# A change to a kernel

A Trainium2 kernel in Tile for eight cores. Each change is traced through the code before it is run; then its result is given, and at the end why.

## The reference

~~~python
import math
import jax, jax.numpy as jnp
from jax import lax
import numpy as np
D_MODEL = 1024
BATCH = 1
SEQ = 2048
DEPTH = 1
CHUNK = 64
Q_BLOCK = 128
HEAD_DIM = 64
D_MIX = D_MODEL
A_HEADS = 8
A_WIDTH = A_HEADS * HEAD_DIM
A_KV_DIM = HEAD_DIM
IDX_HEADS = 4
IDX_DIM = 64
TOPK_MAX = 256
B_HEADS = 8
B_KV_HEADS = 2
B_GROUP = B_HEADS // B_KV_HEADS
B_WIDTH = B_HEADS * HEAD_DIM
WINDOW = 128
WIN_CHUNKS = WINDOW // CHUNK
N_ALIBI = A_HEADS + B_HEADS
ALPHA = (2 * DEPTH) ** 0.25
BETA = (8 * DEPTH) ** -0.25
LN_EPS = 1e-5
SPLITS = (A_WIDTH, A_KV_DIM, A_KV_DIM, A_WIDTH, IDX_HEADS * IDX_DIM, IDX_DIM, IDX_HEADS,
          B_WIDTH, B_KV_HEADS * HEAD_DIM, B_KV_HEADS * HEAD_DIM, B_WIDTH)
IN_COLS = sum(SPLITS)
V_SLICES = (2, 9)
kernel_name = "hybrid_dsa_swa_sink_deepnorm"
def alibi_slopes(n):
    return np.array([2.0 ** (-8.0 * (i + 1) / n) for i in range(n)], dtype=np.float32)
def layer_norm(x, g, b):
    xf = x.astype(jnp.float32)
    mu = jnp.mean(xf, axis=-1, keepdims=True)
    var = jnp.mean(jnp.square(xf - mu), axis=-1, keepdims=True)
    y = (xf - mu) * lax.rsqrt(var + LN_EPS)
    return (y * g.astype(jnp.float32) + b.astype(jnp.float32)).astype(x.dtype)
def sparse_indexed_attention(qa, ka, va, qi, ki, wi, slopes):
    bn, L, _ = qa.shape
    k_top = min(TOPK_MAX, L // 4)
    n_blk = L // Q_BLOCK
    q_b = qa.reshape(bn, n_blk, Q_BLOCK, A_HEADS, HEAD_DIM).transpose(1, 0, 2, 3, 4)
    qi_b = qi.reshape(bn, n_blk, Q_BLOCK, IDX_HEADS, IDX_DIM).transpose(1, 0, 2, 3, 4)
    w_b = wi.reshape(bn, n_blk, Q_BLOCK, IDX_HEADS).transpose(1, 0, 2, 3)
    key_chunk = jnp.arange(L) // CHUNK
    idx_scale = IDX_HEADS ** -0.5 * IDX_DIM ** -0.5
    attn_scale = HEAD_DIM ** -0.5
    slopes = jnp.asarray(slopes)
    def one_block(args):
        blk, q_blk, qi_blk, w_blk = args
        t = blk * Q_BLOCK + jnp.arange(Q_BLOCK)
        t_chunk = t // CHUNK
        dots = jnp.einsum('bqhd,bsd->bqhs', qi_blk, ki).astype(jnp.float32)
        score = jnp.einsum('bqh,bqhs->bqs', w_blk.astype(jnp.float32) * idx_scale,
                           jax.nn.relu(dots))
        visible = key_chunk[None, :] <= t_chunk[:, None]
        score = jnp.where(visible[None], score, -jnp.inf)
        _, idx = lax.top_k(score, k_top)
        k_sel = jax.vmap(lambda kk, ii: kk[ii])(ka, idx)
        v_sel = jax.vmap(lambda vv, ii: vv[ii])(va, idx)
        logits = jnp.einsum('bqhd,bqkd->bqhk', q_blk, k_sel).astype(jnp.float32) * attn_scale
        dist = jnp.abs(t[None, :, None] - idx).astype(jnp.float32)
        logits = logits - slopes[None, None, :, None] * dist[:, :, None, :]
        valid = (idx // CHUNK) <= t_chunk[None, :, None]
        logits = jnp.where(valid[:, :, None, :], logits, -jnp.inf)
        p = jax.nn.softmax(logits, axis=-1).astype(v_sel.dtype)
        return jnp.einsum('bqhk,bqkd->bqhd', p, v_sel)
    out = lax.map(one_block, (jnp.arange(n_blk), q_b, qi_b, w_b))
    return out.transpose(1, 0, 2, 3, 4).reshape(bn, L, A_WIDTH)
def sink_window_attention(qb, kb, vb, sinks, slopes):
    bn, L, _ = qb.shape
    nc = L // CHUNK
    q = qb.reshape(bn, nc, CHUNK, B_KV_HEADS, B_GROUP, HEAD_DIM)
    k = kb.reshape(bn, nc, CHUNK, B_KV_HEADS, HEAD_DIM)
    v = vb.reshape(bn, nc, CHUNK, B_KV_HEADS, HEAD_DIM)
    pad = ((0, 0), (WIN_CHUNKS - 1, 0), (0, 0), (0, 0), (0, 0))
    kp = jnp.pad(k, pad)
    vp = jnp.pad(v, pad)
    k_band = jnp.concatenate([kp[:, j:j + nc] for j in range(WIN_CHUNKS)], axis=2)
    v_band = jnp.concatenate([vp[:, j:j + nc] for j in range(WIN_CHUNKS)], axis=2)
    logits = jnp.einsum('bcqkgd,bcskd->bckgqs', q, k_band).astype(jnp.float32) * HEAD_DIM ** -0.5
    chunk_ids = jnp.arange(nc)[:, None]
    q_pos = chunk_ids * CHUNK + jnp.arange(CHUNK)[None, :]
    k_pos = (chunk_ids - (WIN_CHUNKS - 1)) * CHUNK + jnp.arange(WINDOW)[None, :]
    dist = jnp.abs(q_pos[:, :, None] - k_pos[:, None, :]).astype(jnp.float32)
    sl = jnp.asarray(slopes).reshape(B_KV_HEADS, B_GROUP)
    logits = logits - sl[None, None, :, :, None, None] * dist[None, :, None, None, :, :]
    valid = k_pos >= 0
    logits = jnp.where(valid[None, :, None, None, None, :], logits, -jnp.inf)
    sink = jnp.broadcast_to(sinks.astype(jnp.float32).reshape(1, 1, B_KV_HEADS, B_GROUP, 1, 1),
                            logits.shape[:-1] + (1,))
    p = jax.nn.softmax(jnp.concatenate([logits, sink], axis=-1), axis=-1)[..., :-1]
    out = jnp.einsum('bckgqs,bcskd->bcqkgd', p.astype(v_band.dtype), v_band)
    return out.reshape(bn, L, B_WIDTH)
def hybrid_mixer(x, w_in, w_out, sinks):
    proj = jnp.einsum('bld,dc->blc', x, w_in)
    offsets = [int(o) for o in np.cumsum(SPLITS)[:-1]]
    qa, ka, va, ga, qi, ki, wi, qb, kb, vb, gb = jnp.split(proj, offsets, axis=-1)
    slopes = alibi_slopes(N_ALIBI)
    ya = sparse_indexed_attention(qa, ka, va, qi, ki, wi, slopes[0::2])
    yb = sink_window_attention(qb, kb, vb, sinks, slopes[1::2])
    y = jnp.concatenate([ya * jax.nn.silu(ga), yb * jax.nn.silu(gb)], axis=-1)
    return jnp.einsum('blc,cd->bld', y, w_out)
def setup_float32(seed: int = 0) -> dict:
    key = jax.random.key(0)
    k_x, k_in, k_out, k_sink, k_g, k_b = jax.random.split(key, 6)
    x = jax.random.normal(k_x, (BATCH, SEQ, D_MODEL), jnp.float32)
    col_scale = np.concatenate([np.full((s,), BETA if i in V_SLICES else 1.0, np.float32)
                                for i, s in enumerate(SPLITS)])
    w_in = (jax.random.normal(k_in, (DEPTH, D_MODEL, IN_COLS), jnp.float32)
            * (D_MODEL ** -0.5) * jnp.asarray(col_scale))
    w_out = jax.random.normal(k_out, (DEPTH, D_MIX, D_MODEL), jnp.float32) * (D_MIX ** -0.5) * BETA
    sinks = jax.random.normal(k_sink, (DEPTH, B_HEADS), jnp.float32) * 0.5
    ln_g = 1.0 + 0.02 * jax.random.normal(k_g, (DEPTH, D_MODEL), jnp.float32)
    ln_b = 0.02 * jax.random.normal(k_b, (DEPTH, D_MODEL), jnp.float32)
    return {"x": x, "w_in": w_in, "w_out": w_out, "sinks": sinks, "ln_g": ln_g, "ln_b": ln_b}
def reference_float32(x, w_in, w_out, sinks, ln_g, ln_b):
    for layer in range(DEPTH):
        y = hybrid_mixer(x, w_in[layer], w_out[layer], sinks[layer])
        x = layer_norm(ALPHA * x + y, ln_g[layer], ln_b[layer])
    return x
_drawn_inputs = setup_float32
def setup_float32(seed=0):
    import zlib
    import numpy as np
    out = dict(_drawn_inputs(seed))
    spreads = {}
    factors = {}
    for name, (base, spread) in spreads.items():
        noise = np.random.default_rng([zlib.crc32(name.encode()), seed]).standard_normal(out[name].shape)
        drawn = base * np.exp(spread * noise) if base else spread * noise
        out[name] = __import__('jax').numpy.asarray(drawn.astype(out[name].dtype))
    for name, factor in factors.items():
        out[name] = (out[name] * factor).astype(out[name].dtype)
    return out
def setup_inputs():
    return {k: jnp.asarray(v).astype(jnp.bfloat16) for k, v in setup_float32(0).items()}
def reference(**inputs):
    out = reference_float32(**{k: v.astype(jnp.float32) for k, v in inputs.items()})
    return jax.tree.map(lambda v: v.astype(jnp.bfloat16), out)
~~~

## The kernel

This version passes the check below. Parts that the changes do not touch are left out, as marked.

~~~python
import math
from statistics import NormalDist
import numpy as np
import ml_dtypes
import concourse.bass as bass
import concourse.tile as tile
from concourse import mybir
from concourse.kernels.custom_comms.mesh import tile_mesh_einops_device
from concourse.libnrt import PhysicalAddress, get_dma_mask_from_physical
from concourse.replica_groups import logical_to_physical_core_id
BF = mybir.dt.bfloat16
F32 = mybir.dt.float32
ACTF = mybir.ActivationFunctionType
ALU = mybir.AluOpType
AX = mybir.AxisListType
# ... lines 16 to 21 stand in the diff
SLOPES = np.array([2.0 ** (-8.0 * (i + 1) / 16) for i in range(16)], dtype=np.float32)
SLA, SLB = SLOPES[0::2], SLOPES[1::2]
ALPHA = float(2 ** 0.25)
NEG = -1e30
def input_shard_spec():
    return {}
def split3(v):
    h = v.astype(bf)
    m = (v - h.astype(np.float32)).astype(bf)
    l = (v - h.astype(np.float32) - m.astype(np.float32)).astype(bf)
    return h, m, l
def host_consts():
    ident = np.eye(128, dtype=np.float32)
    perm = np.zeros((128, 128), np.float32)
# ... lines 36 to 41 left out
    T, j = q // 128, q % 128
# ... lines 43 to 45 left out
    alq = np.zeros((8, 8, 8, 256), np.float32)
# ... lines 47 to 51 left out
        th = tt.astype(bf)
        alq[r, 6] = th.astype(np.float32)
        alq[r, 7] = tt - th.astype(np.float32)
    s = np.arange(2048)
    alk = np.zeros((8, 2048), np.float32)
# ... lines 57 to 59 left out
    e2 = np.zeros((8, 128, 8, 2, 8), np.float32)
    sl = np.arange(128)
# ... lines 62 to 67 left out
    eb = np.zeros((8, 128, 2, 4, 8), np.float32)
    for r in range(8):
        for i in range(8):
            d = np.abs(64 + 8 * r + i - sl)
            for hh in range(8):
                eb[r, :, hh // 4, hh % 4, i] = np.exp(-SLB[hh] * d)
    vis = np.zeros((128, 16), np.float32)
# ... lines 75 to 93 stand in the diff
    dgm = np.zeros((72, 128), np.float32)
    dgm[0, 64:] = -1e4
    tsel = np.zeros((128, 128), np.float32)
    tsel[0:2] = EPSZ
    sm = np.tile(np.array([1, -1, 0, 1, 2, 3, 4, 5, 6, 7, 8], np.float32)[None], (128, 1))
    return dict(ident=ident.astype(bf), perm=perm.astype(bf), pal=pal.reshape(128, 256).astype(bf),
                alq=alq.reshape(8, 8, 2048).astype(bf), alk=alk.astype(bf),
                e2=e2.reshape(8, 128, 128).astype(bf), eb=eb.reshape(8, 128, 64).astype(bf),
                vis=vis, tab=tab.reshape(128, 16), tie=tie.astype(bf), tsel=tsel.astype(bf), dgm=dgm.astype(bf), sm=sm)
def kernel(tc, ins, outs):
    nc = tc.nc
    C = {k: nc.inline_tensor(v, name="cst_" + k) for k, v in host_consts().items()}
    x, w_in, w_out = ins["x"][0], ins["w_in"][0], ins["w_out"][0]
    out = outs[0][0]
    ov = out.rearrange("(t c r i) d -> t c i r d", t=2, c=16, r=8, i=8)
    SYNC = mybir.DependencyInfo(mybir.DependencyClass.Sync, mybir.DependencyReason.DATA)
    with (
        tc.sbuf_pool(name="pers", bufs=1) as P,
        tc.sbuf_pool(name="work", bufs=2) as W,
        tc.sbuf_pool(name="work1", bufs=1) as W1,
        tc.psum_pool(name="psa", bufs=2) as PSA,
        tc.psum_pool(name="psl", bufs=2) as PSL,
# ... lines 116 to 122 stand in the diff
            return PSL.tile([128, 2, 512], F32, name="pl")
# ... lines 124 to 171 stand in the diff
        nc.gpsimd.dma_start(out=tsel[:], in_=C["tsel"][:, :])
        dgm = P.tile([72, 128], BF, name="dgm")
        nc.gpsimd.dma_start(out=dgm[:], in_=C["dgm"][:, :])
# ... lines 175 to 186 stand in the diff
                                in_=ins["sinks"][0:1, 4 * kv:4 * kv + 4].broadcast_to([64, 4]))
        lg = P.tile([128, 1024], BF, name="lg")
        lb = P.tile([128, 1024], BF, name="lb")
        nc.gpsimd.dma_start(out=lg[:], in_=ins["ln_g"][0:1, :].broadcast_to([128, 1024]))
        nc.gpsimd.dma_start(out=lb[:], in_=ins["ln_b"][0:1, :].broadcast_to([128, 1024]))
        xkT = early[:, 2048:4096].rearrange("p (k c) -> p k c", k=8)
        xqT = P.tile([128, 8, 256], BF, name="xqT")
        def xpose(src, dst, idn):
            for t in range(2):
# ... lines 196 to 198 left out
                eng = nc.vector.tensor_copy if t == 0 else nc.scalar.copy
                eng(dst[:, :, 128 * t:128 * t + 128], pt)
        def projT(ps, lhs, rhs):
            for k in range(8):
# ... lines 203 to 219 stand in the diff
        projT(ps[:, 0:256], lambda k: w_kb[:, k, 0:128], xkT)
        nc.scalar.copy(S2[:, 0:256], ps[:, 0:256])
        for a in range(2):
            ps = psa()
# ... lines 224 to 226 left out
            for k in range(8):
                nc.tensor.matmul(ps[:, 64:192], lhsT=xkT[:, k, 128 * a:128 * a + 128], rhs=w_kb[:, k, 128:256],
                                 start=(k == 0), stop=(k == 7))
            o = 256 + 196 * a
            nc.vector.tensor_copy(S2[:, o:o + 64], ps[:, 0:64])
# ... lines 232 to 238 stand in the diff
        def vb_blk(c0, kv):
            o = 256 + 196 * (c0 % 2) + 65 + 64 * kv
            return R2[:, c0 // 2, o:o + 64]
        xpose(xq, xqT, perm)
        qi = P.tile([128, 4, 256], BF, name="qi")
# ... lines 244 to 250 left out
        dg = P.tile([128, 2, 4, 128], BF, name="dg")
        for t in range(2):
            ps = psa()
            for k in range(8):
                nc.tensor.matmul(ps[:, 0:4], lhsT=xqT[:, k, 128 * t:128 * t + 128], rhs=w_qi[:, k, 320:324],
                                 start=(k == 0), stop=(k == 7))
# ... lines 257 to 263 stand in the diff
            nc.vector.tensor_scalar(qa[0:64, 2 * m + 1, :], ps[64:128, 0:256], 0.125, None, ALU.mult)
# ... lines 265 to 328 stand in the diff
        ones = P.tile([128, 64], BF, name="ones")
        nc.gpsimd.memset(ones[:], 1.0)
# ... lines 331 to 373 left out
        def window_out(g):
            po = psa()
            pl = psa()
            for u in range(16):
                n = 16 * g + u
                c = cs(n)
                for kv in range(2):
                    if c % 2 == 1:
                        vv = vb_blk((c - 1) // 2, kv)
                    else:
                        vv = vbS[:, c // 2, 64 * kv:64 * kv + 64]
                    nc.tensor.matmul(po[64 * kv:64 * kv + 64, 32 * u:32 * u + 32], lhsT=vv,
                                     rhs=Pb[:, n, 32 * kv:32 * kv + 32], start=True, stop=True, skip_group_check=True)
            for kv in range(2):
                nc.tensor.matmul(pl[64 * kv:64 * kv + 64, :], lhsT=ones[:],
                                 rhs=Pb[:, 16 * g:16 * g + 16, 32 * kv:32 * kv + 32], start=True, stop=True,
                                 skip_group_check=True)
            ls = W1.tile([128, 16, 4, 8], F32, name="ls")
            nc.vector.tensor_tensor(ls[:], pl[:].rearrange("p (c j i) -> p c j i", j=4, i=8),
                                    es[:].unsqueeze(1).unsqueeze(3).broadcast_to([128, 16, 4, 8]), ALU.add)
# ... lines 394 to 413 stand in the diff
            diag = b >= 8 * t
            for g in range(2):
                lv = ps2[:, g, 0:4 * nq].rearrange("p (h q) -> p h q", h=4)
                nc.tensor.matmul(lv, lhsT=R1[0:72, b // 2, 1, 128 * (b % 2):128 * (b % 2) + 128],
                                 rhs=qa[0:72, 4 * g:4 * g + 4, 128 * t:128 * t + nq], start=True, stop=not diag)
                if diag:
                    nc.tensor.matmul(lv[:, :, nq - 8:nq], lhsT=dgm[:],
                                     rhs=ones[0:72, 0:32].rearrange("p (h q) -> p h q", h=4), start=False, stop=True)
# ... lines 422 to 527 stand in the diff
                pt = psbf()
                for b in range(8):
                    nc.tensor.transpose(pt[:, b, :], sel[t][:, 1024 * q + 128 * b:1024 * q + 128 * b + 128], ident[:])
                nc.scalar.copy(mT[t][:, 8 * q:8 * q + 8, :], pt)
        def attn_pv(t, O, b):
            nq = NQ[t][b]
            nb = 8 * t + 8
            V.tensor_tensor(Pv(t, b), Pv(t, b), mT[t][:, b, 0:nq].unsqueeze(1).broadcast_to([128, 8, nq]), ALU.mult)
            for h in range(8):
                nc.tensor.matmul(O[0:nq, h // 4, 65 * (h % 4):65 * (h % 4) + 65], lhsT=Pv(t, b)[:, h, :],
                                 rhs=va_blk(b), start=(b == 0 and h % 4 == 0), stop=(b == nb - 1),
                                 skip_group_check=True)
        every = [nc.dram_tensor("every%d" % t, [7, 128, 1024], BF) for t in range(2)]
        def finish_tile(t, O, cc):
            Ov = O[:, :, 0:260].rearrange("p g (h e) -> p g h e", e=65)
# ... lines 543 to 551 stand in the diff
            yT = W1.tile([128, 4, 128], BF, name="yT")
            nc.scalar.copy(yT[:], pt[:, 0:4, :])
            st = W.tile([128, 2, 6], F32, name="st")
            po = psl()
            for n2 in range(2):
                sl = slice(512 * n2, 512 * n2 + 512)
# ... lines 558 to 563 left out
            mv = W.tile([128, 2], F32, name="mv")
# ... lines 565 to 567 left out
            nc.scalar.activation(rs[:], rs[:], ACTF.Exp, scale=-0.5)
            yn = W1.tile([128, 1024], BF, name="yn")
            V.tensor_scalar(yn[:], po[:].rearrange("p a b -> p (a b)"), mv[:, 0:1], rs[:], ALU.subtract, ALU.mult)
            V.tensor_tensor(yn[:], yn[:], lg[:], ALU.mult)
            yo = W.tile([128, 1024], BF, name="yo")
# ... lines 573 to 578 stand in the diff
                rank = arm.logical % 8
                base = arm.logical - rank
                phys = [logical_to_physical_core_id(base + q, arm.node_id_4) for q in range(8)]
                masks = [get_dma_mask_from_physical(phys[q], phys[0]) for q in range(8)]
                if rank == 0:
                    if t == 0:
                        cc.wait_entry_barrier(synchronizes=[ev])
                    cc.wait_inc(recv, sum(m.bit_count() for m in masks[1:]), acquire=[ev])
                    for c in range(16):
                        nc.sync.dma_start(out=ov[t, 15 - c, :, 1:8, :],
                                          in_=every[t][:, 8 * c:8 * c + 8, :].rearrange("r i d -> i r d"))
                else:
# ... lines 591 to 611 stand in the diff
        def pull(n):
            for _ in range(n):
                f = next(it_bg, None)
# ... lines 615 to 629 stand in the diff
        with tc.collective(replica_groups=GROUP, shared_outs=[e[:, :, :] for e in every], sems=2) as cc:
            for t in range(2):
                mask_T(t)
                O = PSO.tile([128, 2, 512], F32, name="O")
# ... lines 634 to 636 left out
~~~

## The check

Each version is built for the chip and then run in the instruction-level simulator with its race detector on. The run must end, and the outputs must be finite and agree with the reference within bounds. A version can fail by a data race, a semaphore race, a deadlock, NaN or inf, wrong values, a read of memory that it has not written, or a refusal by the build. The simulator fills memory that was never written with NaN and refuses most reads of bytes that still belong to an earlier tile. Tile gives a tile its slot at its first write; tiles of one tag take their slots in the order in which the code first writes them, while other ready work may be reordered; a deadlock over slots is found when the kernel is built. The race detector takes semaphore waits and drains, with what follows from them, as order. Queue order serves between TensorE's matmuls and transposes, except in the row-tile case below; on another engine it does not order a compute instruction's write after an earlier compute instruction's read, whatever the distance. It also counts as data races, when nothing orders them, two engines on one PSUM bank and 32-partition quadrant, reads included; two matmuls from different row tiles of one tiling mode into one bank and quadrant; and two Pool instructions in which different Q7 cores both read or both write the same 16 partitions, the cores being counted from each operand's start partition. A wait on an engine's compute instruction covers its earlier compute instructions. Most reads of SBUF or PSUM bytes last written under another tensor's name are refused, padding included.

## Change 1, to the kernel above

~~~diff
--- before.py
+++ after.py
@@ -16,6 +16,9 @@
 bf = ml_dtypes.bfloat16
 GROUP = [list(range(8))]
 NP = 8
+NBD = 384
+NBA = 2048 - NBD
+PEN = 2.0 ** 83
 GAM = 0.75
 EPSZ = 2.0 ** -100
 DZ = float(-EPSZ * 2050)
@@ -75,19 +78,19 @@
     for p in range(128):
         vis[p] = np.where(np.arange(16) <= 15 - p // 8, 0.0, NEG)
     nd = NormalDist()
-    tab = np.zeros((128, 2, 8), np.float32)
+    tab = np.zeros((128, 8, 2), np.float32)
     for t in range(2):
         nk = 1024 * (t + 1)
         for p in range(128):
             n = 64 * (16 * t + 15 - p // 8 + 1)
             kr = min(256, n)
-            tg = kr - 3.5
+            tg = kr - 4.0
             ah = 1.01 * math.sqrt(nk / (tg - 1.0) - 1.0)
             al = 1.01 * math.sqrt(max(nk / (n - tg) - 1.0, 0.01))
             z = nd.inv_cdf(1 - kr / n) if kr < n else -3.0
             fh = min(n * (1 - nd.cdf(ah)) - tg, -1.0)
             fl = max(n * (1 - nd.cdf(-al)) - tg, 1.0)
-            tab[p, t] = [z, ah, -al, tg, nk / 2 - tg, -1e29 if n <= 256 else 1e38, fh, fl]
+            tab[p, :, t] = [z, ah, -al, tg, (NBA / 2 if t else 0) - tg, -1e29 if n <= 256 else 1e38, fh, fl]
     tie = np.zeros((2, 2048), np.float32)
     tie[0] = -((s + 1) // 128 * 128)
     tie[1] = -((s + 1) % 128)
@@ -116,7 +119,6 @@
         tc.psum_pool(name="pso", bufs=1) as PSO,
         nc.allow_low_precision("bf16"),
     ):
-        pid = nc.sync.partition_id()
         def psa():
             return PSA.tile([128, 512], F32, name="ps")
         def psl():
@@ -124,48 +126,42 @@
         def psbf():
             t = PSA.tile([128, 512], F32, name="ps")
             return t[:].bitcast(BF).rearrange("p (k c) -> p k c", k=8)
-        ident = P.tile([128, 128], BF, name="ident")
-        perm = P.tile([128, 128], BF, name="perm")
-        nc.sync.dma_start(out=ident[:], in_=C["ident"][:, :])
+        wv = w_in.rearrange("(k p) c -> p k c", p=128)
         early = P.tile([128, 7168], BF, name="early")
         xk = early[:, 0:2048].rearrange("p (a d) -> p a d", a=2)
-        nc.sync.dma_start(out=xk, in_=x[bass.ds(pid * 256, 256), :].rearrange("(a p) d -> p a d", p=128))
-        wv = w_in.rearrange("(k p) c -> p k c", p=128)
         def loadw(name, c0, n, o=None):
             if o is None:
                 tl = P.tile([128, 8, n], BF, name=name)[:]
             else:
                 tl = early[:, o:o + 8 * n].rearrange("p (k c) -> p k c", k=8)
-            nc.sync.dma_start(out=tl, in_=wv[:, :, c0:c0 + n])
-            return tl
-        w_qi = loadw("w_qi", 1152, 324)
-        w_kv = loadw("w_kv", 512, 128, 4096)
-        nc.sync.dma_start(out=perm[:], in_=C["perm"][:, :])
+            return tl, nc.sync.dma_start(out=tl, in_=wv[:, :, c0:c0 + n])
+        w_qi, _ = loadw("w_qi", 1152, 324)
+        w_kv, _ = loadw("w_kv", 512, 128, 4096)
+        pid = nc.scalar.partition_id()
+        nc.scalar.dma_start(out=xk, in_=x[bass.ds(pid * 256, 256), :].rearrange("(a p) d -> p a d", p=128))
+        ident = P.tile([128, 128], BF, name="ident")
+        perm = P.tile([128, 128], BF, name="perm")
+        nc.scalar.dma_start(out=ident[:], in_=C["ident"][:, :])
+        w_kb, _ = loadw("w_kb", 1988, 256, 5120)
         xq = P.tile([128, 2, 1024], BF, name="xq")
         xv = x.rearrange("(t c r i) d -> t r c i d", t=2, c=16, r=8, i=8)
+        nc.scalar.dma_start(out=perm[:], in_=C["perm"][:, :])
         for t in range(2):
-            nc.sync.dma_start(out=xq[:, t, :], in_=xv[t, bass.ds(pid, 1), :, :, :])
-        w_kb = loadw("w_kb", 1988, 256, 5120)
-        big = P.tile([128, 17408], BF, name="big")
-        WOFF = {0: 0, 640: 4096, 1476: 8192, 2244: 12288}
-        def loadbig(c0):
-            v = big[:, WOFF[c0]:WOFF[c0] + 4096].rearrange("p (k c) -> p k c", k=8)
-            return v, nc.sync.dma_start(out=v, in_=wv[:, :, c0:c0 + 512])
-        w_qa, _ = loadbig(0)
-        w_qb, _ = loadbig(1476)
-        w_ga, d_ga = loadbig(640)
-        w_gb, d_gb = loadbig(2244)
-        wo = P.tile([128, 8, 1024], BF, name="wo")
-        d_wo = [nc.sync.dma_start(out=wo[:, 0:4, :], in_=w_out[0:512, :].rearrange("(k p) c -> p k c", p=128))]
-        for kv in range(2):
-            d_wo.append(nc.sync.dma_start(out=wo[64 * kv:64 * kv + 64, 4:8, :],
-                                          in_=w_out[512 + 256 * kv:768 + 256 * kv, :].rearrange("(k p) c -> p k c", p=64)))
+            nc.scalar.dma_start(out=xq[:, t, :], in_=xv[t, bass.ds(pid, 1), :, :, :])
+        e2 = P.tile([128, 8, 16], BF, name="e2")
+        eb = P.tile([128, 64], BF, name="eb")
+        qa = P.tile([128, 8, 256], BF, name="qa")
+        R1 = P.tile([128, 8, 2, 256], BF, name="R1")
+        nc.scalar.dma_start(out=R1[64:72, :, 1, :], in_=C["alk"].rearrange("a (r c) -> a r c", r=8))
+        nc.scalar.dma_start(out=qa[64:72, :, :], in_=C["alq"][bass.ds(pid, 1), :, :].rearrange("o a (h q) -> (o a) h q", h=8))
+        nc.scalar.dma_start(out=e2[:], in_=C["e2"][bass.ds(pid, 1), :, :].rearrange("o p (h c) -> (o p) h c", h=8))
+        nc.scalar.dma_start(out=eb[:], in_=C["eb"][bass.ds(pid, 1), :, :].rearrange("o p c -> (o p) c"))
         pal = P.tile([128, 2, 128], BF, name="pal")
         nc.gpsimd.dma_start(out=pal[:], in_=C["pal"].rearrange("p (a q) -> p a q", a=2))
         vis = P.tile([128, 16], F32, name="vis")
         nc.gpsimd.dma_start(out=vis[:], in_=C["vis"][:, :])
-        tab = P.tile([128, 2, 8], F32, name="tab")
-        nc.gpsimd.dma_start(out=tab[:], in_=C["tab"].rearrange("p (t c) -> p t c", t=2))
+        tab = P.tile([128, 8, 2], F32, name="tab")
+        nc.gpsimd.dma_start(out=tab[:], in_=C["tab"].rearrange("p (c t) -> p c t", t=2))
         sm = P.tile([128, 11], F32, name="sm")
         nc.gpsimd.dma_start(out=sm[:], in_=C["sm"][:, :])
         tsel = P.tile([128, 128], BF, name="tsel")
@@ -175,12 +171,6 @@
         tie = P.tile([128, 2048], BF, name="tie")
         nc.gpsimd.memset(tie[:], 0.0)
         nc.gpsimd.dma_start(out=tie[0:2, :], in_=C["tie"][:, :])
-        e2 = P.tile([128, 8, 16], BF, name="e2")
-        nc.sync.dma_start(out=e2[:], in_=C["e2"][bass.ds(pid, 1), :, :].rearrange("o p (h c) -> (o p) h c", h=8))
-        eb = P.tile([128, 64], BF, name="eb")
-        nc.sync.dma_start(out=eb[:], in_=C["eb"][bass.ds(pid, 1), :, :].rearrange("o p c -> (o p) c"))
-        qa = P.tile([128, 8, 256], BF, name="qa")
-        nc.sync.dma_start(out=qa[64:72, :, :], in_=C["alq"][bass.ds(pid, 1), :, :].rearrange("o a (h q) -> (o a) h q", h=8))
         sk = P.tile([128, 4], BF, name="sk")
         for kv in range(2):
             nc.gpsimd.dma_start(out=sk[64 * kv:64 * kv + 64, :],
@@ -203,17 +193,11 @@
                 nc.tensor.matmul(ps, lhsT=lhs(k), rhs=rhs[:, k, :], start=(k == 0), stop=(k == 7))
         xpose(xk, xkT, ident)
         S1 = P.tile([64, 2, 256], BF, name="S1")
-        R1 = P.tile([128, 8, 2, 256], BF, name="R1")
         nc.gpsimd.memset(R1[64:128, :, 0, :], 0.0)
-        nc.sync.dma_start(out=R1[64:72, :, 1, :], in_=C["alk"].rearrange("a (r c) -> a r c", r=8))
         ps = psa()
         projT(ps[0:64, 0:256], lambda k: w_qi[:, k, 256:320], xkT)
         projT(ps[0:64, 256:512], lambda k: w_kv[:, k, 0:64], xkT)
         s1 = nc.vector.tensor_copy(S1[:].rearrange("p a c -> p (a c)"), ps[0:64, :])
-        tile_mesh_einops_device(tc, R1[0:64].rearrange("p r a c -> p r (a c)"), S1[:].rearrange("p a c -> p (a c)"),
-                                repeat="R p f -> S p R f", replica_groups=GROUP)
-        for d in [d_ga, d_gb] + d_wo:
-            tc.add_manual_dep(d.ins, s1.ins.name, SYNC, reason="bulk loads behind the first exchange")
         S2 = P.tile([128, 648], BF, name="S2")
         R2 = P.tile([128, 8, 648], BF, name="R2")
         ps = psa()
@@ -232,7 +216,12 @@
             nc.vector.tensor_copy(S2[:, o + 65:o + 193], ps[:, 64:192])
             nc.gpsimd.memset(S2[:, o + 64:o + 65], 1.0)
             nc.gpsimd.memset(S2[:, o + 193:o + 196], 0.0)
-        tile_mesh_einops_device(tc, R2[:], S2[:], repeat="R p f -> S p R f", replica_groups=GROUP)
+        with tc.collective(replica_groups=GROUP, shared_outs=[R1[0:64], R2[:]], sems=2) as cg:
+            n1 = cg.remote_dma_broadcast_einops(R1[0:64].rearrange("p r a c -> p r (a c)"), S1[:].rearrange("p a c -> p (a c)"),
+                                                remote_sem=cg.sems[0], repeat="R p f -> S p R f")
+            n2 = cg.remote_dma_broadcast_einops(R2[:], S2[:], remote_sem=cg.sems[1], repeat="R p f -> S p R f")
+            cg.wait_inc(cg.sems[0], n1, acquire=[R1[0:64]])
+            cg.wait_inc(cg.sems[1], n2, acquire=[R2[:]])
         def va_blk(b):
             o = 256 + 196 * (b % 2)
             return R2[:, b // 2, o:o + 65]
@@ -257,7 +246,58 @@
             nc.vector.tensor_copy(wi[:, t, :], ps[:, 0:4])
             for h in range(4):
                 nc.gpsimd.tensor_scalar(dg[:, t, h, :], ident[:], wi[:, t, h:h + 1], None, ALU.mult)
-        for m in range(4):
+        NK = [1024, 2048]
+        Sc = [P.tile([128, NK[t]], F32, name="Sc%d" % t) for t in range(2)]
+        bs = P.tile([128, 2, 4, 6], F32, name="bs")
+        def score(t, sc):
+            R = W.tile([128, 4, 512], BF, name="R")
+            first = None
+            for g in range(2):
+                ps2 = psl()
+                for u in range(2):
+                    mm = nc.tensor.matmul(ps2[:, u, :], lhsT=qi[0:72, 2 * g + u, 128 * t:128 * t + 128],
+                                          rhs=R1[0:72, 2 * sc:2 * sc + 2, 0, :], start=True, stop=True)
+                    first = first or mm
+                if g == 0 or sc % 2 == 1:
+                    nc.scalar.activation(R[:, 2 * g:2 * g + 2, :], ps2[:], ACTF.Relu)
+                else:
+                    nc.vector.tensor_scalar(R[:, 2:4, :], ps2[:], 0.0, None, ALU.max)
+            ps = psa()
+            nc.tensor.matmul(ps[:], lhsT=tsel[:], rhs=tie[:, 512 * sc:512 * sc + 512], start=True, stop=False)
+            for h in range(4):
+                nc.tensor.matmul(ps[:], lhsT=dg[:, t, h, :], rhs=R[:, h, :], start=False, stop=(h == 3))
+            nc.vector.bn_stats(bs[:, t, sc, :], ps[:])
+            vo = sc * 8 - (16 if t == 1 else 0)
+            dst = Sc[t][:, 512 * sc:512 * sc + 512]
+            if vo < 0:
+                nc.scalar.copy(dst, ps[:])
+            else:
+                nc.vector.tensor_tensor(dst.rearrange("p (c s) -> p c s", s=64), ps[:].rearrange("p (c s) -> p c s", s=64),
+                                        vis[:, vo:vo + 8].unsqueeze(2).broadcast_to([128, 8, 64]), ALU.add)
+            return first
+        first = score(1, 0)
+        big = P.tile([128, 16384], BF, name="big")
+        WOFF = {0: 0, 640: 4096, 1476: 8192, 2244: 12288}
+        def behind(d):
+            tc.add_manual_dep(d.ins, first.ins.name, SYNC, reason="bulk loads behind the first exchange")
+        def loadbig(c0):
+            v = big[:, WOFF[c0]:WOFF[c0] + 4096].rearrange("p (k c) -> p k c", k=8)
+            behind(nc.sync.dma_start(out=v, in_=wv[:, :, c0:c0 + 512]))
+            return v
+        w_qa = loadbig(0)
+        w_qb = loadbig(1476)
+        w_ga = loadbig(640)
+        w_gb = loadbig(2244)
+        wo = P.tile([128, 8, 1024], BF, name="wo")
+        behind(nc.sync.dma_start(out=wo[:, 0:4, :], in_=w_out[0:512, :].rearrange("(k p) c -> p k c", p=128)))
+        for kv in range(2):
+            behind(nc.sync.dma_start(out=wo[64 * kv:64 * kv + 64, 4:8, :],
+                                     in_=w_out[512 + 256 * kv:768 + 256 * kv, :].rearrange("(k p) c -> p k c", p=64)))
+        for sc in range(1, 4):
+            score(1, sc)
+        for sc in range(2):
+            score(0, sc)
+        def proj_qa(m):
             ps = psa()
             projT(ps[:, 0:256], lambda k: w_qa[:, k, 128 * m:128 * m + 128], xqT)
             nc.scalar.mul(qa[0:64, 2 * m, :], ps[0:64, 0:256], 0.125)
@@ -265,64 +305,37 @@
         qb = P.tile([128, 32, 2, 4, 8], BF, name="qb")
         nc.gpsimd.memset(qb[0:64, :, 1], 0.0)
         nc.gpsimd.memset(qb[64:128, :, 0], 0.0)
+        def proj_qb(m):
+            ps = psa()
+            projT(ps[:, 0:256], lambda k: w_qb[:, k, 128 * m:128 * m + 128], xqT)
+            for u in range(2):
+                kv, j = (2 * m + u) // 4, (2 * m + u) % 4
+                eng = nc.scalar.mul if u == 0 else nc.vector.tensor_scalar_mul
+                eng(qb[64 * kv:64 * kv + 64, :, kv, j, :],
+                    ps[64 * u:64 * u + 64, 0:256].rearrange("p (c i) -> p c i", i=8), 0.125)
+        gA = P.tile([128, 2, 512], BF, name="gA")
         gB = P.tile([128, 4, 256], BF, name="gB")
-        for j in range(4):
-            ps = psa()
-            for k in range(8):
-                for kv in range(2):
-                    nc.tensor.matmul(ps[64 * kv:64 * kv + 64, 0:256],
-                                     lhsT=w_qb[:, k, 256 * kv + 64 * j:256 * kv + 64 * j + 64], rhs=xqT[:, k, :],
-                                     start=(k == 0), stop=(k == 7), skip_group_check=True)
-            for kv in range(2):
-                sl = slice(64 * kv, 64 * kv + 64)
-                eng = nc.scalar.mul if kv == 0 else nc.vector.tensor_scalar_mul
-                eng(qb[sl, :, kv, j, :], ps[sl, 0:256].rearrange("p (c i) -> p c i", i=8), 0.125)
-        NK = [1024, 2048]
-        Sc = [P.tile([128, NK[t]], F32, name="Sc%d" % t) for t in range(2)]
-        bs = P.tile([128, 2, 4, 6], F32, name="bs")
-        for t in range(2):
-            for sc in range(NK[t] // 512):
-                R = W.tile([128, 4, 512], BF, name="R")
-                for g in range(2):
-                    ps2 = psl()
-                    for u in range(2):
-                        nc.tensor.matmul(ps2[:, u, :], lhsT=qi[0:72, 2 * g + u, 128 * t:128 * t + 128],
-                                         rhs=R1[0:72, 2 * sc:2 * sc + 2, 0, :], start=True, stop=True)
-                    if g == 0:
-                        nc.scalar.activation(R[:, 0:2, :], ps2[:], ACTF.Relu)
-                    else:
-                        nc.vector.tensor_scalar(R[:, 2:4, :], ps2[:], 0.0, None, ALU.max)
-                ps = psa()
-                nc.tensor.matmul(ps[:], lhsT=tsel[:], rhs=tie[:, 512 * sc:512 * sc + 512], start=True, stop=False)
-                for h in range(4):
-                    nc.tensor.matmul(ps[:], lhsT=dg[:, t, h, :], rhs=R[:, h, :], start=False, stop=(h == 3))
-                nc.vector.bn_stats(bs[:, t, sc, :], ps[:])
-                vo = sc * 8 - (16 if t == 1 else 0)
-                dst = Sc[t][:, 512 * sc:512 * sc + 512]
-                if vo < 0:
-                    nc.scalar.copy(dst, ps[:])
-                else:
-                    nc.vector.tensor_tensor(dst.rearrange("p (c s) -> p c s", s=64), ps[:].rearrange("p (c s) -> p c s", s=64),
-                                            vis[:, vo:vo + 8].unsqueeze(2).broadcast_to([128, 8, 64]), ALU.add)
-        gA = P.tile([128, 2, 512], BF, name="gA")
-        def gate(dst, ps, n):
-            th = W1.tile([128, 512], BF, name="th")
-            nc.scalar.activation(th[:, 0:n], ps, ACTF.Tanh, scale=0.5)
-            nc.vector.scalar_tensor_tensor(dst, th[:, 0:n], 1.0, ps, ALU.add, ALU.mult)
-        for t in range(2):
+        def sigm(ps, n):
+            th = W1.tile([128, 512], F32, name="th")
+            nc.scalar.activation(th[:, 0:n], ps, ACTF.Exp, scale=-1.0)
+            nc.gpsimd.tensor_scalar(th[:, 0:n], th[:, 0:n], 1.0, 1.0, ALU.mult, ALU.add)
+            nc.vector.reciprocal(th[:, 0:n], th[:, 0:n])
+            return th
+        def gate_a(t):
             ps = psa()
             for k in range(8):
                 nc.tensor.matmul(ps[:], lhsT=xqT[:, k, 128 * t:128 * t + 128], rhs=w_ga[:, k, :],
                                  start=(k == 0), stop=(k == 7))
-            gate(gA[:, t, :], ps[:], 512)
-        for j in range(4):
-            ps = psa()
-            for k in range(8):
-                for kv in range(2):
-                    nc.tensor.matmul(ps[64 * kv:64 * kv + 64, 0:256],
-                                     lhsT=w_gb[:, k, 256 * kv + 64 * j:256 * kv + 64 * j + 64], rhs=xqT[:, k, :],
-                                     start=(k == 0), stop=(k == 7), skip_group_check=True)
-            gate(gB[:, j, :], ps[:, 0:256], 256)
+            th = sigm(ps[:], 512)
+            nc.vector.tensor_tensor(gA[:, t, :], th[:], ps[:], ALU.mult)
+        def gate_b(m):
+            ps = psa()
+            projT(ps[:, 0:256], lambda k: w_gb[:, k, 128 * m:128 * m + 128], xqT)
+            th = sigm(ps[:, 0:256], 256)
+            for u in range(2):
+                kv, j = (2 * m + u) // 4, (2 * m + u) % 4
+                nc.vector.tensor_tensor(gB[64 * kv:64 * kv + 64, j, :], th[64 * u:64 * u + 64, 0:256],
+                                        ps[64 * u:64 * u + 64, 0:256], ALU.mult)
         def cs(n):
             return 15 - n if n < 16 else 47 - n
         Pb = P.tile([128, 32, 64], BF, name="Pb")
@@ -394,20 +407,21 @@
             rc = W1.tile([128, 512], F32, name="rc")
             nc.vector.reciprocal(rc[:], ls[:].rearrange("p c j i -> p (c j i)"))
             tmp = W1.tile([128, 512], F32, name="tmp")
-            nc.vector.scalar_tensor_tensor(tmp[:], po[:], 0.5, rc[:], ALU.mult, ALU.mult)
+            nc.vector.scalar_tensor_tensor(tmp[:], po[:], 1.0, rc[:], ALU.mult, ALU.mult)
             nc.gpsimd.tensor_tensor(yB[:, 16 * g:16 * g + 16],
                                     tmp[:].rearrange("p (c j i) -> p c j i", j=4, i=8),
                                     gB[:, :, 128 * g:128 * g + 128].rearrange("p j (c i) -> p c j i", i=8), ALU.mult)
-        BIGP = P.tile([128, 17408], BF, name="big")
+        PB = [P.tile([128, 7168], BF, name="early"), P.tile([128, 16384], BF, name="big")]
         NQ = [[128 - 16 * max(0, b - 8 * t) for b in range(8 * t + 8)] for t in range(2)]
-        off, o = {}, 0
+        off = {}
         for t in range(2):
+            o = 0
             for b in range(8 * t + 8):
                 off[t, b] = o
                 o += 8 * NQ[t][b]
         def Pv(t, b):
             nq = NQ[t][b]
-            return BIGP[:, off[t, b]:off[t, b] + 8 * nq].rearrange("p (h q) -> p h q", h=8)
+            return PB[t][:, off[t, b]:off[t, b] + 8 * nq].rearrange("p (h q) -> p h q", h=8)
         def attn_exp(t, b):
             nq = NQ[t][b]
             ps2 = psl()
@@ -422,106 +436,110 @@
             nc.scalar.activation(Pv(t, b).rearrange("p (g h) q -> p g (h q)", g=2), ps2[:, :, 0:4 * nq], ACTF.Exp)
             if b >= 8 * t:
                 nc.gpsimd.tensor_tensor(Pv(t, b)[:, :, nq - 16:nq], Pv(t, b)[:, :, nq - 16:nq], e2[:], ALU.mult)
+        I32 = mybir.dt.int32
         junkd = P.tile([128, 1024], BF, name="junkd")
         junka = P.tile([128, 2048], BF, name="junka")
         zc = P.tile([128, 4], F32, name="zc")
+        nc.gpsimd.memset(zc[:, 0:1], 0.0)
+        nc.gpsimd.memset(zc[:, 1:2], DZ)
         nc.gpsimd.memset(zc[:, 2:3], 1e-36)
         nc.gpsimd.memset(zc[:, 3:4], 1e-5)
-        nc.gpsimd.memset(zc[:, 0:1], 0.0)
-        nc.gpsimd.memset(zc[:, 1:2], DZ)
-        LH = [P.tile([128, 2, 2], F32, name="LH%d" % t) for t in range(2)]
-        X = [[P.tile([128, 2], F32, name="X%d%d" % (t, u)) for u in range(2)] for t in range(2)]
-        E = [P.tile([128, 2], F32, name="E%d" % t) for t in range(2)]
-        sc_ = [P.tile([128, 16], F32, name="sc%d" % t) for t in range(2)]
-        mk = [P.tile([128, 4], mybir.dt.int32, name="mk%d" % t) for t in range(2)]
         V = nc.vector
-        def count_dve(t, thr, f):
-            cnt = sc_[t][:, 0:1]
-            V.tensor_scalar(junkd[:], Sc[t][:, 0:1024], thr, None, ALU.is_ge, ALU.add, accum_out=cnt)
-            return lambda: V.tensor_scalar(f, cnt, tab[:, t, 3:4], None, ALU.subtract)
-        def count_act(t, thr, f):
-            ca = sc_[t][:, 1:2]
-            n = NK[t]
-            nc.scalar.activation(junka[:, 0:n], Sc[t][:], ACTF.Sign, bias=thr, scale=-1.0, accum_out=ca)
-            return lambda: V.tensor_scalar(f, ca, -0.5, tab[:, t, 4:5], ALU.mult, ALU.add)
-        def count(t, thr, f):
-            return (count_dve if t == 0 else count_act)(t, thr, f)
-        def search_init(t):
-            S_, L = sc_[t], LH[t]
-            lin, mv, sg, f2 = S_[:, 2:5], S_[:, 5:7], S_[:, 7:8], S_[:, 8:10]
-            nch = NK[t] // 512
-            V.bn_aggr(mv, bs[:, t, 0:nch, :])
-            nc.scalar.activation(sg, mv[:, 1:2], ACTF.Ln, bias=zc[:, 2:3])
+        TT = V.tensor_tensor
+        def st(name, shape, dt=F32):
+            return P.tile([128] + shape, dt, name=name)[:]
+        LH = st("LH", [2, 2, 2])
+        X = [st("X%d" % u, [2, 2]) for u in range(2)]
+        E = st("E", [2, 2])
+        cA, cD, cS, uB = (st("c%d" % u, [1]) for u in range(4))
+        d_, w_, e_, c1, c2 = (st("s%d" % u, [2]) for u in range(5))
+        m2, m3 = st("m2", [2, 2], I32), st("m3", [2], I32)
+        nc.gpsimd.memset(LH[:, 0, 0, :], DZ)
+        nc.gpsimd.memset(LH[:, 1, 0, :], 0.0)
+        nc.gpsimd.memset(E, 100.0)
+        def count(thr, f):
+            nc.scalar.activation(junka[:, 0:NBA], Sc[1][:, NBD:2048], ACTF.Sign, bias=thr(1), scale=-1.0, accum_out=cS)
+            V.tensor_scalar(junkd[:], Sc[0][:], thr(0), None, ALU.is_ge, ALU.add, accum_out=cA)
+            V.tensor_scalar(junkd[:, 0:NBD], Sc[1][:, 0:NBD], thr(1), None, ALU.is_ge, ALU.add, accum_out=cD)
+            TT(f[:, 0:1], cA, tab[:, 4, 0:1], ALU.add)
+            TT(uB, cD, tab[:, 4, 1:2], ALU.add)
+            V.scalar_tensor_tensor(f[:, 1:2], cS, -0.5, uB, ALU.mult, ALU.add)
+        def interpolate(dst):
+            TT(d_, LH[:, 0, 1, :], LH[:, 1, 1, :], ALU.subtract)
+            TT(w_, LH[:, 1, 0, :], LH[:, 0, 0, :], ALU.subtract)
+            V.reciprocal(d_, d_)
+            TT(w_, w_, LH[:, 0, 1, :], ALU.mult)
+            TT(w_, w_, d_, ALU.mult)
+            TT(dst, w_, LH[:, 0, 0, :], ALU.add)
+        def search_stats():
+            mv, sg, lin = st("mv", [2, 2]), st("sg", [2]), st("lin", [3, 2])
+            for t in range(2):
+                V.bn_aggr(mv[:, t, :], bs[:, t, 0:NK[t] // 512, :])
+            nc.scalar.activation(sg, mv[:, :, 1], ACTF.Ln, bias=zc[:, 2:3])
             nc.scalar.activation(sg, sg, ACTF.Exp, scale=0.5)
-            V.tensor_scalar(lin, tab[:, t, 0:3], sg, mv[:, 0:1], ALU.mult, ALU.add)
-            count(t, zc[:, 0:1], f2[:, 0:1])()
-            count(t, zc[:, 1:2], f2[:, 1:2])()
-            V.tensor_copy(L[:, 0, 0:1], zc[:, 1:2])
-            V.tensor_copy(L[:, 0, 1:2], f2[:, 1:2])
-            V.tensor_copy(L[:, 1, 0:1], zc[:, 0:1])
-            V.tensor_copy(L[:, 1, 1:2], f2[:, 0:1])
-            pm, nm = mk[t][:, 0:1], mk[t][:, 1:2]
-            V.tensor_scalar(pm, f2[:, 0:1], 0.0, None, ALU.is_gt)
-            V.tensor_scalar(nm, f2[:, 1:2], 0.0, None, ALU.is_lt)
-            hp, ln = S_[:, 10:12], S_[:, 12:14]
-            V.tensor_copy(hp[:, 0:1], lin[:, 1:2])
-            V.tensor_copy(hp[:, 1:2], tab[:, t, 6:7])
-            V.tensor_copy(ln[:, 0:1], lin[:, 2:3])
-            V.tensor_copy(ln[:, 1:2], tab[:, t, 7:8])
-            tmpH = S_[:, 14:16]
-            V.tensor_copy(tmpH, L[:, 0, :])
-            V.copy_predicated(L[:, 0, :], pm.broadcast_to([128, 2]), L[:, 1, :])
-            V.copy_predicated(L[:, 1, :], pm.broadcast_to([128, 2]), hp)
-            V.copy_predicated(L[:, 1, :], nm.broadcast_to([128, 2]), tmpH)
-            V.copy_predicated(L[:, 0, :], nm.broadcast_to([128, 2]), ln)
-            nxt(t, X[t][0][:, 0:1])
-            w, c1, c2 = S_[:, 0:1], S_[:, 1:2], S_[:, 5:6]
-            V.tensor_scalar(w, L[:, 1, 0:1], L[:, 0, 0:1], 0.05, ALU.subtract, ALU.mult)
-            V.tensor_tensor(c1, L[:, 0, 0:1], w, ALU.add)
-            V.tensor_tensor(c2, L[:, 1, 0:1], w, ALU.subtract)
-            V.tensor_scalar(c1, lin[:, 0:1], c1, c2, ALU.max, ALU.min)
-            V.tensor_tensor(mk[t][:, 2:3], pm, nm, ALU.max)
-            V.copy_predicated(X[t][0][:, 0:1], mk[t][:, 2:3], c1)
-            V.memset(E[t][:], 100.0)
-        def nxt(t, dst):
-            L, S_ = LH[t], sc_[t]
-            d_, w = S_[:, 6:7], S_[:, 7:8]
-            V.tensor_scalar(d_, L[:, 0, 1:2], L[:, 1, 1:2], None, ALU.subtract)
-            V.tensor_scalar(w, L[:, 1, 0:1], L[:, 0, 0:1], L[:, 0, 1:2], ALU.subtract, ALU.mult)
-            V.reciprocal(d_, d_)
-            V.tensor_scalar(dst, w, d_, L[:, 0, 0:1], ALU.mult, ALU.add)
-        def step_count(t, it):
-            x_ = X[t][it % 2]
-            fin = count(t, x_[:, 0:1], x_[:, 1:2])
-            return fin
-        def step_update(t, it, fin):
-            x_ = X[t][it % 2]
-            L = LH[t]
-            V.tensor_scalar(L[:, :, 1], L[:, :, 1], GAM, None, ALU.mult)
-            fin()
-            m2 = mk[t][:, 0:2]
+            TT(lin, tab[:, 0:3, :], sg.unsqueeze(1).broadcast_to([128, 3, 2]), ALU.mult)
+            TT(lin, lin, mv[:, :, 0].unsqueeze(1).broadcast_to([128, 3, 2]), ALU.add)
+            HP, LN = st("HP", [2, 2]), st("LN", [2, 2])
+            V.tensor_copy(HP[:, 0, :], lin[:, 1, :])
+            V.tensor_copy(HP[:, 1, :], tab[:, 6, :])
+            V.tensor_copy(LN[:, 0, :], lin[:, 2, :])
+            V.tensor_copy(LN[:, 1, :], tab[:, 7, :])
+            return lin, HP, LN
+        def search_init(lin, HP, LN):
+            count(lambda t: zc[:, 0:1], LH[:, 1, 1, :])
+            count(lambda t: zc[:, 1:2], LH[:, 0, 1, :])
+            pm, nm, L0 = st("pm", [2], I32), st("nm", [2], I32), st("L0", [2, 2])
+            def b2(m):
+                return m.unsqueeze(1).broadcast_to([128, 2, 2])
+            V.tensor_scalar(pm, LH[:, 1, 1, :], 0.0, None, ALU.is_gt)
+            V.tensor_scalar(nm, LH[:, 0, 1, :], 0.0, None, ALU.is_lt)
+            V.tensor_copy(L0, LH[:, 0])
+            V.copy_predicated(LH[:, 0], b2(pm), LH[:, 1])
+            V.copy_predicated(LH[:, 1], b2(pm), HP)
+            V.copy_predicated(LH[:, 1], b2(nm), L0)
+            V.copy_predicated(LH[:, 0], b2(nm), LN)
+            TT(pm, pm, nm, ALU.max)
+            TT(c2, LH[:, 1, 0, :], LH[:, 0, 0, :], ALU.subtract)
+            V.tensor_scalar(c2, c2, 0.05, None, ALU.mult)
+            TT(c1, LH[:, 0, 0, :], c2, ALU.add)
+            TT(c2, LH[:, 1, 0, :], c2, ALU.subtract)
+            TT(c1, c1, lin[:, 0, :], ALU.max)
+            TT(c1, c1, c2, ALU.min)
+            interpolate(X[0][:, 0, :])
+            V.copy_predicated(X[0][:, 0, :], pm, c1)
+        def search_pass(it):
+            x_, xn = X[it % 2], X[(it + 1) % 2]
+            f = x_[:, 1, :]
+            count(lambda t: x_[:, 0, t:t + 1], f)
             if it < NP - 1:
-                V.tensor_scalar(m2, sm[:, 0:2], x_[:, 1:2], 0.0, ALU.mult, ALU.is_gt)
-                V.copy_predicated(L[:], m2.unsqueeze(2).broadcast_to([128, 2, 2]), x_[:].unsqueeze(1).broadcast_to([128, 2, 2]))
-                nxt(t, X[t][(it + 1) % 2][:, 0:1])
-            e_ = sc_[t][:, 10:11]
-            V.tensor_scalar(e_, x_[:, 1:2], 0.5, x_[:, 1:2], ALU.add, ALU.mult)
-            V.tensor_scalar(mk[t][:, 2:3], e_, 20.0, None, ALU.is_le)
-            V.copy_predicated(E[t][:], mk[t][:, 2:3].broadcast_to([128, 2]), x_[:])
+                V.tensor_scalar(m2[:, 0, :], f, 0.0, None, ALU.is_gt)
+                V.tensor_scalar(m2[:, 1, :], f, 0.0, None, ALU.is_le)
+                V.copy_predicated(LH, m2.unsqueeze(2).broadcast_to([128, 2, 2, 2]),
+                                  x_.unsqueeze(1).broadcast_to([128, 2, 2, 2]))
+                interpolate(xn[:, 0, :])
+            TT(e_, f, f, ALU.mult)
+            V.tensor_scalar(m3, e_, 16.0, None, ALU.is_le)
+            V.copy_predicated(E, m3.unsqueeze(1).broadcast_to([128, 2, 2]), x_)
+            if it < NP - 2:
+                V.tensor_scalar(LH[:, :, 1, :], LH[:, :, 1, :], GAM, None, ALU.mult)
         sel = [P.tile([128, NK[t]], BF, name="sel%d" % t) for t in range(2)]
         mT = [P.tile([128, 8 * t + 8, 128], BF, name="mT%d" % t) for t in range(2)]
+        Wt = [P.tile([128, NK[t]], F32, name="Wt%d" % t) for t in range(2)]
+        cat = P.tile([128, 2, 9], F32, name="cat")
+        nE = st("nE", [2])
+        def extract_pen():
+            V.tensor_scalar(nE, E[:, 0, :], -PEN, None, ALU.mult)
+            for t in range(2):
+                pen = Wt[t][:]
+                nc.scalar.activation(pen, Sc[t][:], ACTF.Relu, bias=nE[:, t:t + 1], scale=PEN)
+                (V if t == 0 else nc.gpsimd).tensor_tensor(Wt[t][:], Sc[t][:], pen, ALU.subtract)
         def extract(t):
-            n = NK[t]
-            cat = P.tile([128, 9], F32, name="cat%d" % t)
-            nc.scalar.activation(junka[:, 0:n], Sc[t][:], ACTF.Sign, bias=E[t][:, 0:1], scale=-1.0)
-            Wt = P.tile([128, 2048], F32, name="Wt")
-            V.scalar_tensor_tensor(Wt[:, 0:n], junka[:, 0:n], 1e32, Sc[t][:], ALU.mult, ALU.min)
-            V.max(cat[:, 1:9], Wt[:, 0:n])
-            V.tensor_copy(cat[:, 0:1], E[t][:, 0:1])
-            jj, T, o9 = sc_[t][:, 0:1], sc_[t][:, 1:2], sc_[t][:, 2:11]
-            V.tensor_scalar(jj, E[t][:, 1:2], -1.0, 3.5, ALU.mult, ALU.add)
-            V.scalar_tensor_tensor(o9, sm[:, 2:11], jj, cat[:], ALU.is_equal, ALU.mult, accum_out=T)
-            V.tensor_tensor(T, T, tab[:, t, 5:6], ALU.min)
+            V.max(cat[:, t, 1:9], Wt[t][:])
+            V.tensor_copy(cat[:, t, 0:1], E[:, 0, t:t + 1])
+            jj, T, o9 = st("jj%d" % t, [1]), st("T%d" % t, [1]), st("o9%d" % t, [9])
+            V.tensor_scalar(jj, E[:, 1, t:t + 1], -1.0, 4.0, ALU.mult, ALU.add)
+            V.scalar_tensor_tensor(o9, sm[:, 2:11], jj, cat[:, t, :], ALU.is_equal, ALU.mult, accum_out=T)
+            TT(T, T, tab[:, 5, t:t + 1], ALU.min)
             V.tensor_scalar(sel[t][:], Sc[t][:], T, None, ALU.is_ge)
         def mask_T(t):
             for q in range(t + 1):
@@ -543,9 +561,9 @@
             rl = W.tile([128, 2, 4], F32, name="rl")
             V.reciprocal(rl[:], Ov[:, :, :, 64])
             ya = W1.tile([128, 2, 4, 64], F32, name="ya")
-            V.tensor_tensor(ya[:], Ov[:, :, :, 0:64], rl[:].unsqueeze(3).broadcast_to([128, 2, 4, 64]), ALU.mult)
+            TT(ya[:], Ov[:, :, :, 0:64], rl[:].unsqueeze(3).broadcast_to([128, 2, 4, 64]), ALU.mult)
             yg = W.tile([128, 512], BF, name="yg")
-            V.scalar_tensor_tensor(yg[:], ya[:].rearrange("p g h e -> p (g h e)"), 0.5, gA[:, t, :], ALU.mult, ALU.mult)
+            V.scalar_tensor_tensor(yg[:], ya[:].rearrange("p g h e -> p (g h e)"), 1.0, gA[:, t, :], ALU.mult, ALU.mult)
             pt = psbf()
             for k in range(4):
                 nc.tensor.transpose(pt[:, k, :], yg[:, 128 * k:128 * k + 128], ident[:])
@@ -573,6 +591,8 @@
             V.tensor_tensor(yo[:], yn[:], lb[:], ALU.add)
             ship(t, yo, cc)
         def ship(t, yo, cc):
+            for c in range(16):
+                nc.sync.dma_start(out=ov[t, 15 - c, :, 0, :], in_=yo[8 * c:8 * c + 8, :])
             recv = cc.sems[t]
             ev = every[t][:, :, :]
             for arm in tc.SwitchCoreId([mybir.EngineType.Pool, mybir.EngineType.SP], n=512):
@@ -591,21 +611,25 @@
                     to = PhysicalAddress.from_phys(phys[0], node_id=arm.node_id_4)
                     cc.remote_dma(every[t][rank - 1, :, :], yo[:], remote_sem=recv, pid=to.pnc, routing_id=to.rid,
                                   dma_engine_mask=masks[rank])
-            for c in range(16):
-                (nc.sync if c % 2 else nc.scalar).dma_start(out=ov[t, 15 - c, :, 0, :], in_=yo[8 * c:8 * c + 8, :])
         yBT = [P.tile([128, 4, 128], BF, name="yBT%d" % t) for t in range(2)]
         def wfin(t):
             nc.gpsimd.tensor_copy(yBT[t][:].rearrange("p j (c i) -> p j c i", i=8),
                                   yB[:, 16 * t:16 * t + 16].rearrange("p c j i -> p j c i"))
+        for m in range(4):
+            proj_qa(m)
+        for m in range(4):
+            proj_qb(m)
+        sst = search_stats()
         bg = []
         for g in range(4):
             bg.append(lambda g=g: window_logits(g))
-        bg.insert(2, window_first)
+            bg.append(lambda g=g: gate_b(g))
+        bg.insert(4, window_first)
+        bg += [lambda: gate_a(0), lambda: gate_a(1)]
         for b in range(8):
             bg.append(lambda b=b: attn_exp(0, b))
         for g in range(2):
-            bg.append(lambda g=g: window_out(g))
-            bg.append(lambda g=g: wfin(g))
+            bg.append(lambda g=g: (window_out(g), wfin(g)))
         for b in range(16):
             bg.append(lambda b=b: attn_exp(1, b))
         it_bg = iter(bg)
@@ -615,15 +639,12 @@
                 if f is None:
                     return
                 f()
-        search_init(0)
-        search_init(1)
-        pull(3)
+        search_init(*sst)
+        pull(6)
         for it in range(NP):
-            f0 = step_count(0, it)
-            f1 = step_count(1, it)
-            step_update(0, it, f0)
+            search_pass(it)
             pull(3)
-            step_update(1, it, f1)
+        extract_pen()
         extract(0)
         extract(1)
         pull(99)
~~~

### Trace

1. Hunks in order.
- Constants NBD=384, NBA=1664, PEN=2^83. `tab` becomes (128,8,2), with `tg = kr - 4.0`.
- Loads are split over sync and scalar; `pid` is now on scalar; bulk loads leave the head.
- `e2`, `eb`, `qa[64:72]` and `R1[64:72,:,1]` load earlier.
- Two `tile_mesh_einops_device` calls become one `tc.collective` with two semaphores.
- Score blocks become `score(t, sc)`, run before the q projections. Bulk loads go behind `first`.
- `big` shrinks to 16384. Gates use Exp, add and reciprocal.
- `PB` takes second tiles of tags `early` and `big`.
- The search handles both tiles at once; extraction uses a Relu penalty.
- `ship` issues the own-row stores earlier; the background list is reordered.

2. Loads and first writers. `R1[64:72,:,1,:]` comes by DMA, `R1[64:128,:,0,:]` by memset, `R1[0:64]` by the exchange. `score` reads `R1[0:72, ..., 0, :]` and `attn_exp` reads `R1[0:72, ..., 1, ...]`, so each row read has a writer. `qa[64:72]` comes by DMA and `qa[0:64]` from `proj_qa`, called before any background item. In `early`, xk is 0:2048, xkT 2048:4096, w_kv 4096:5120 and w_kb 5120:7168: disjoint.

3. Exchange. Is a peer's landing area protected? `shared_outs=[R1[0:64], R2[:]]` names both areas, and neither slot has an earlier tenant. The first send increments `cg.sems[0]` and is awaited with n1 and `acquire=[R1[0:64]]`; the second uses `cg.sems[1]` with n2. No increment of one can meet the other's wait. There is no explicit `wait_entry_barrier`. The later collective's non-zero ranks likewise call `cc.remote_dma` without one, and only rank 0, which sends nothing, waits explicitly, so sending appears to carry its own readiness. The helper's inside is not printed; nothing printed contradicts this.

4. Can `behind` close a cycle? `add_manual_dep(d.ins, first.ins.name, ...)` makes each bulk load wait for the first score matmul. That matmul needs `qi` (w_qi, xq), R1 and the exchange, whose sends need xk, w_kv and w_kb. None of these is a bulk load. w_qi, w_kv and w_kb precede the bulk loads on sync. No cycle.

5. Slots of `early` and `big`. `PB` is created before `proj_qa` and the gates read old `big`, but the slot is given at first write. First write of new `early` is `attn_exp(0,0)`; of new `big`, `attn_exp(1,0)`. The list is wl0, gb0, wl1, gb1, window_first, wl2, gb2, wl3, gb3, ga0, ga1, then the exps, with the two `window_out` items between those of t=0 and those of t=1. All old readers come earlier. Extent for t=0: 8·(128+112+...+16)=4608 ≤ 7168. For t=1: 8·(1024+576)=12800 ≤ 16384. Each `Pv` is written whole before its read.

6. Gates. Is column 128m+64u the old head? Head 2m+u gives kv=(2m+u)//4 and j=(2m+u)%4; the old column 256kv+64j is the same. m=3, u=1 gives kv=1, j=3. x·sigmoid replaces (1+tanh)·x·0.5, and both later 0.5 factors become 1.0. The Pool step touches only SBUF `th`. The VectorE products take one PSUM and one SBUF input, within the Trainium skill's PSUM limit of one tensor input from PSUM. `gB` is complete before `window_out`.

7. Count. For t=1, ACT sums sign(thr−x) over 1664 elements, so the greater count is 832 − s/2; `tab[:,4,1]` holds 832−tg and `cD` adds the first 384. For t=0 the entry is −tg and `cA` covers 1024. The `tab` DMA splits 16 as (c t), matching (8,2).

8. Acceptance. Old: (f+0.5)f ≤ 20 with tg=kr−3.5 accepted cnt−kr from −8 to 0. New: f² ≤ 16 with tg=kr−4 accepts the same. jj=4−f=kr−cnt lies in 0..8, matching `sm[:,2:11]`.

9. Integer f permits f=0. Does interpolation divide by zero? A later f=0 goes to the high side through `is_le`, while low f stays above 0, so d_>0 and the next point is the high point again. At init both ends could be 0 only if count(0)=count(DZ)=kr−4, which needs a row with no zero score; zeros occur where all four ReLUs vanish, and such a coincidence is remote. The interpolation would then divide by zero in that row. Remote, not excluded.

10. GAM now scales after interpolation. From pass 1 the retained side has been scaled before its next use, as before; pass 0 differs, and search convergence does not hang on it. Masks: m2 [128,2,2] broadcasts to [128,2,2,2], matching LH (side, x/f, t) and x_ broadcast over side. Three free dimensions each.

11. Penalty. `Relu(PEN*Sc − PEN*E)` is exact in sign because PEN is a power of two. For visible keys it stays near 1e27. For Sc=−1e30 the product is about −1e55, which becomes −inf in the affine; Relu gives 0, so Wt=−1e30 and nothing infinite is stored. In the tie region a gap of 2^-100 becomes 2^-17, well below the candidates of about −2^-100·k. A wrong order needs the cut to lie within a few keys past the last zero, where penalised ties can outrank small negatives; then at most a few lowest keys of such a row are lost. That is a small deviation in few rows. For n≤256, `min` with −1e29 still selects all visible keys.

12. Space. Wt +4 KiB, th +1 KiB, big −2 KiB, small tiles little: about +3 KiB. Printed tiles, including an estimated vbS and yB, sum to about 181,200 bytes in `pers`, 14,700 in `work` and 13,300 in `work1`: 209,200 against about 212,800. Lines 331 to 373 are left out, so the total cannot be closed; the margin is thin but positive on what is printed.

13. Ship. The own rows `ov[...,0,:]` and the gathered rows `1:8` are disjoint, and both readers of `yo` only read. `st` inside `finish_tile` is a local name, so the helper `st` is not broken. PSUM tags and bufs are unchanged; a gate holds one of two PSA buffers and `window_out` takes two only after the gates end.

14. Weighing: no certain fault appears. The riskiest new access is the remote write into `R1[0:64]` and `R2`, closed by `shared_outs` and the two `wait_inc` calls with `acquire`. Remaining doubt is SBUF space, the −inf inside the Relu affine, and the rare tie cut. The forecast is a pass.

Verdict before the run: it passes the check (chance of passing: 73 in 100).

### Result

The version produced NaN or inf.

~~~text
concourse.bass_interp.WorkerFailure: Worker process crashed during simulation: 1 (exit code 1), 2 (exit code 1), 3 (exit code 1), 4 (exit code 1), 5 (exit code 1), 6 (exit code 1), 7 (exit code 1), 8 (exit code 1)
Worker 1 raised bass_rust.NonfiniteError: dt.float32@Sc0_333_set:[[1024, 128], [1, 1024]]_scaled_and_biased has 61440 nonfinite elements, 46.875%
(The other workers' errors are in this exception's `raised`, and on stderr.)
~~~

## Trying a fix

Step 11 of the trace saw this infinity but took it for harmless, because Relu turns it into 0. The message refuses `scaled_and_biased`, the affine value before the function. In `extract_pen` the change multiplies Sc by PEN = 2^83, about 9.7e24; at a masked score of -1e30 that is about -1e55. The count fits: 16 groups of 8 partitions mask 0 to 15 chunks of 64, so 8·64·120 = 61440 elements. Sc1 has the same mask. The mask must stay finite after the factor and the -1e29 cut must stay above it, so both shrink and PEN survives. A related infinity waits beside step 9: f = 0 at DZ gives X = DZ, pass 0 makes both ends (DZ, 0), and `V.reciprocal(d_, d_)` meets zero. Treating that f as the high end cures it.

~~~diff
--- before.py
+++ after.py
@@ -77,5 +77,5 @@
     vis = np.zeros((128, 16), np.float32)
     for p in range(128):
-        vis[p] = np.where(np.arange(16) <= 15 - p // 8, 0.0, NEG)
+        vis[p] = np.where(np.arange(16) <= 15 - p // 8, 0.0, -1e12)
     nd = NormalDist()
     tab = np.zeros((128, 8, 2), np.float32)
@@ -91,5 +91,5 @@
             fh = min(n * (1 - nd.cdf(ah)) - tg, -1.0)
             fl = max(n * (1 - nd.cdf(-al)) - tg, 1.0)
-            tab[p, :, t] = [z, ah, -al, tg, (NBA / 2 if t else 0) - tg, -1e29 if n <= 256 else 1e38, fh, fl]
+            tab[p, :, t] = [z, ah, -al, tg, (NBA / 2 if t else 0) - tg, -1e11 if n <= 256 else 1e38, fh, fl]
     tie = np.zeros((2, 2048), np.float32)
     tie[0] = -((s + 1) // 128 * 128)
@@ -493,5 +493,5 @@
                 return m.unsqueeze(1).broadcast_to([128, 2, 2])
             V.tensor_scalar(pm, LH[:, 1, 1, :], 0.0, None, ALU.is_gt)
-            V.tensor_scalar(nm, LH[:, 0, 1, :], 0.0, None, ALU.is_lt)
+            V.tensor_scalar(nm, LH[:, 0, 1, :], 0.0, None, ALU.is_le)
             V.tensor_copy(L0, LH[:, 0])
             V.copy_predicated(LH[:, 0], b2(pm), LH[:, 1])
~~~

The masked product is now about -9.7e36, inside float32, and visible scores stay far above -1e11. Penalised keys may now rank below masked ones, but `jj` never exceeds the visible keys left below the cut, so neither is chosen. With `is_le` the low end always has f above 0, so `d_` stays positive. No tile or order changes. Left are the tie cut of step 11, rows that the search misses, and faults later than the extraction. Chance of passing: 77 in 100.

The patched version passed the check.

The run confirms that finite affine values clear the reported failure; the patched version was not run on a chip. The patch cures the overflow and keeps the Relu penalty and `PEN`. It gives up mask depth: -1e12 for hidden keys, so penalised visible keys can rank below them. The `is_le` hunk was not tested alone. "f = 0 at DZ gives X = DZ" needs a negative f at 0; with f = 0 there too, the first `interpolate` already divides by zero.

## Why change 1 failed

The Trainium skill's ScalarE page gives the rule: an ACTIVATE computes `out = func(scale * in + bias)` in fp32. Here `scale * in` overflows to -inf before the function, and the simulator refuses that value. Before the change `extract` used `ACTF.Sign` with `scale=-1.0`, which left the mask at its own size, and the factor 1e32 met only the Sign output.

The intermediate never reaches memory: Relu of a very negative value is expected to store 0. On a chip this should do no harm, but it was not run there. The two mask constants of the patch therefore serve mainly to meet the check: for the same cut, the selected keys are expected to be the same.

The trace in hindsight. Step 11 found the place and closed with "nothing infinite is stored". It assumed that only stored values count, whereas the simulator also tests the affine's result. `PEN`, `NEG` and the activation line were enough to foresee the inf, and step 11 did foresee it; that the check is applied to the affine's result is shown by the message. Step 14 even listed it among its doubts and ranked it away.

Step 9 covers only the zero denominator at init, when neither `pm` nor `nm` fires. Its claim that low f stays above 0 holds for updates by `is_gt`, but not for an initial low end of exactly 0. With a negative high end, that case reaches a zero denominator after pass 0, without the coincidence that step 9 asked for. The patched version's `is_le` sends every zero low end to the `nm` branch and closes both cases.

To carry over. When a change scales masked data inside a ScalarE activation, multiply the mask constant by the scale and add the bias in fp32: this checker refuses a nonfinite affine result even where the function would clamp it to a finite value.
